# A change to a kernel

A Trainium2 kernel in raw Bass. Each change is traced through the code before it is run; then its result is given, and at the end why.

## The inputs

From the reference program:

~~~python
D_MODEL = 1024
BATCH = 1
SEQ = 2048
DEPTH = 2
CHUNK = 64
N_MIXERS = 2
N_ATTN_LAYERS = (DEPTH + 1) // 2
N_RNN_LAYERS = DEPTH // 2
ATTN_HEADS = 16
ATTN_HEAD_DIM = D_MODEL // ATTN_HEADS
ATTN_WIDTH = ATTN_HEADS * ATTN_HEAD_DIM
Q_BLOCK = 128
RNN_WIDTH = D_MODEL
RNN_BLOCK_WIDTH = 256
RNN_BLOCKS = RNN_WIDTH // RNN_BLOCK_WIDTH
CONV_WIDTH = 4
LRU_C = 8.0
DEEPNORM_ALPHA = (2.0 * DEPTH) ** 0.25
DEEPNORM_BETA = (8.0 * DEPTH) ** -0.25
LN_EPS = 1e-5
kernel_name = "fox_rglru_deepnorm_hybrid"
_drawn_inputs = setup_inputs
def setup_inputs(seed: int = 0) -> dict:
    key = jax.random.key(seed)
    ks = jax.random.split(key, 16)
    nA, nR = N_ATTN_LAYERS, N_RNN_LAYERS
    f32 = jnp.float32
    x = jax.random.normal(ks[0], (BATCH, SEQ, D_MODEL), f32)
    ln_g = 1.0 + 0.02 * jax.random.normal(ks[1], (DEPTH, D_MODEL), f32)
    ln_b = 0.02 * jax.random.normal(ks[2], (DEPTH, D_MODEL), f32)
    attn_w_in = jax.random.normal(ks[3], (nA, D_MODEL, 4 * ATTN_WIDTH + ATTN_HEADS), f32) * D_MODEL ** -0.5
    attn_b_f = jax.random.uniform(ks[4], (nA, ATTN_HEADS), f32, 1.0, 4.0)
    attn_w_out = jax.random.normal(ks[5], (nA, ATTN_WIDTH, D_MODEL), f32) * (ATTN_WIDTH ** -0.5 * DEEPNORM_BETA)
    rnn_w_in = jax.random.normal(ks[6], (nR, D_MODEL, 2 * RNN_WIDTH), f32) * D_MODEL ** -0.5
    rnn_conv_w = jax.random.normal(ks[7], (nR, CONV_WIDTH, RNN_WIDTH), f32) * CONV_WIDTH ** -0.5
    rnn_conv_b = 0.02 * jax.random.normal(ks[8], (nR, RNN_WIDTH), f32)
    rnn_w_a = jax.random.normal(ks[9], (nR, RNN_BLOCKS, RNN_BLOCK_WIDTH, RNN_BLOCK_WIDTH), f32) * RNN_BLOCK_WIDTH ** -0.5
    rnn_b_a = 0.02 * jax.random.normal(ks[10], (nR, RNN_WIDTH), f32)
    rnn_w_i = jax.random.normal(ks[11], (nR, RNN_BLOCKS, RNN_BLOCK_WIDTH, RNN_BLOCK_WIDTH), f32) * RNN_BLOCK_WIDTH ** -0.5
    rnn_b_i = 0.02 * jax.random.normal(ks[12], (nR, RNN_WIDTH), f32)
    a0 = jax.random.uniform(ks[13], (nR, RNN_WIDTH), f32, 0.9, 0.999)
    rnn_lambda = jnp.log(a0) - jnp.log1p(-a0)
    rnn_w_out = jax.random.normal(ks[14], (nR, RNN_WIDTH, D_MODEL), f32) * (RNN_WIDTH ** -0.5 * DEEPNORM_BETA)
    return {
        "x": x, "ln_g": ln_g, "ln_b": ln_b,
        "attn_w_in": attn_w_in, "attn_b_f": attn_b_f, "attn_w_out": attn_w_out,
        "rnn_w_in": rnn_w_in, "rnn_conv_w": rnn_conv_w, "rnn_conv_b": rnn_conv_b,
        "rnn_w_a": rnn_w_a, "rnn_b_a": rnn_b_a, "rnn_w_i": rnn_w_i, "rnn_b_i": rnn_b_i,
        "rnn_lambda": rnn_lambda, "rnn_w_out": rnn_w_out,
    }
def setup_inputs(seed=0):
    import zlib
    import numpy as np
    out = dict(_drawn_inputs(seed))
    spreads = {}
    factors = {'rnn_conv_b': 5.87, 'rnn_b_a': 64.0, 'rnn_b_i': 55.859}
    for name, (base, spread) in spreads.items():
        noise = np.random.default_rng([zlib.crc32(name.encode()), seed]).standard_normal(out[name].shape)
        drawn = base * np.exp(spread * noise) if base else spread * noise
        out[name] = __import__('jax').numpy.asarray(drawn.astype(out[name].dtype))
    for name, factor in factors.items():
        out[name] = (out[name] * factor).astype(out[name].dtype)
    return out
~~~

## The kernel

This version passes the check below. Parts that the changes do not touch are left out, as marked.

~~~python
import itertools
from contextlib import ExitStack
import concourse.bass as bass
from concourse import mybir
P = 128
BANK = 512
ALU = mybir.AluOpType
ACT = mybir.ActivationFunctionType
F32 = mybir.dt.float32
F32R = mybir.dt.float32r
BF16 = mybir.dt.bfloat16
AX_X = mybir.AxisListType.X
# ... lines 13 to 32 left out
def project(nc, stage, x, w, groups, gate_bias=None, cum=None):
# ... lines 34 to 38 left out
    S, D = x.shape
    KC = D // P
    ST = S // P
# ... lines 42 to 44 left out
    RING = 4
# ... lines 46 to 67 left out
    with ExitStack() as ctx:
# ... lines 69 to 117 left out
        def sync(sp, behind):
# ... lines 119 to 132 left out
            def store(t):
# ... lines 134 to 143 left out
                elif kind == "rows":
# ... lines 145 to 192 left out
        def tensor(pe):
            pe.wait_ge(ident_ready, 2)
            def turn(t):
                pe.wait_ge(*slot_sem(t))
                for b in range(2):
                    k = (2 * t + b) % 4
                    wait(pe, high_out, 2 * t + b - 3)
                    wait(pe, low_out, 2 * t + b - 3)
                    for c in range(4):
                        mm = nc.tensor.transpose(tps[k][:, c, :], slot(t)[:, (4 * b + c) * P:(4 * b + c + 1) * P],
                                                 ident[:, :])
                    mm.then_inc(x_turned, 1)
# ... lines 205 to 256 left out
            for t in range(4):
                turn(t)
            for c in range(NS):
                for b in range(4):
                    if b == 3 and c + 1 < NS:
                        turn(4 * c + 7)
# ... lines 263 to 266 left out
                    if b < 3 and c + 1 < NS:
                        turn(4 * c + 4 + b)
# ... lines 269 to 417 left out
        HELD["project"] = {
# ... lines 419 to 425 left out
            "summed": lambda e: (e.wait_ge(f_dve, 6 * NS + 1), e.wait_ge(f_scan, NS)),
# ... lines 427 to 432 left out
def attend(nc, stage, qs, ks, vs, gs, cum, ys):
    pa, ident = HELD.pop("project"), HELD["ident"]
    pa_sync, pa_gpsimd, pa_tensor, pa_scalar, pa_vector = pa["programs"]
    S = qs.shape[2]
# ... lines 437 to 440 left out
    STEPS = 2 * QT
# ... lines 442 to 460 left out
    with ExitStack() as ctx:
# ... lines 462 to 530 left out
        summed = a.sem("summed")
# ... lines 532 to 620 left out
        def gpsimd(pool):
            pa_gpsimd(pool)
            pa["summed"](pool)
# ... lines 624 to 635 left out
            def add_halves(n):
                pool.wait_ge(moved, 2 * n + 2)
                nc.gpsimd.tensor_tensor(att[:, n % AR, :], att[:, n % AR, :], low_sum[:, n % 2, :], ALU.add)\
                    .then_inc(summed, 1)
            def finish(n):
# ... lines 641 to 647 left out
                wait(pool, summed, n + 1)
# ... lines 649 to 657 left out
        def tensor(pe):
            pa_tensor(pe)
            def score(it, s, j):
# ... lines 661 to 664 left out
                elif i == 0 and j == 0:
# ... lines 666 to 675 left out
            def turn(it, s, j):
                if j == 0:
                    wait(pe, probs_ready, it * STEPS + s + 1)
                c = first[s] + j
                wait(pe, low_out, it * CH + c - TB + 1)
                if it == 0 and c == 0:
                    pa["out"](pe)
                for k in range(width(s, j) // P):
                    t0 = (j * PB + k) * P
                    mm = nc.tensor.transpose(tps[c % TB][:, k, :], probs[s % ROWS][:, t0:t0 + P], ident[:, :])
                mm.then_inc(turned, 1)
            def weigh(it, g, lo, hi):
                hp, gh, b = g // GT, g % GT, g % 2
                KT = 2 * gh + 2
                if lo == 0:
# ... lines 691 to 693 left out
                    elif gh == 0:
# ... lines 695 to 710 left out
            def step(it, s, begun):
# ... lines 712 to 723 left out
                for j in range(parts):
                    if order and order[j][0]:
                        turn(t_it, t_s, order[j][1])
                    elif order:
# ... lines 728 to 741 left out
        def scalar(act, beside):
# ... lines 743 to 761 left out
            def move(it, g):
# ... lines 763 to 771 left out
                wait(act, summed, n - 1)
# ... lines 773 to 775 left out
            def step(it, s, begun):
                def at(d, run):
# ... lines 778 to 780 left out
                    elif n < 0 and begun:
# ... lines 782 to 795 left out
        def vector(dve, beside):
# ... lines 797 to 833 left out
            def finish(n):
# ... lines 835 to 841 left out
                dve.wait_ge(summed, n + 1)
# ... lines 843 to 847 left out
            def step(it, s, begun):
                def at(d, run):
# ... lines 850 to 852 left out
                    elif n < 0 and begun:
# ... lines 854 to 890 left out
def recur(nc, stage, us, gs, conv_w, conv_b, w_a, b_a, w_i, b_i, lam, w_out, x1, ln_g, ln_b, out):
# ... lines 892 to 896 left out
    S, D = x1.shape
    ys1 = nc.dram_tensor("y_gated", (2, D, S), F32, kind="Internal").ap()
    KC, ST = D // P, S // P
    NC = S // BANK
    BLOCKS = w_a.shape[0]
    CT = 2
    STEPS = BLOCKS * NC
    STRIPS = 4 * BLOCKS
    TILES = STRIPS * NC
    RING = 4
# ... lines 907 to 924 left out
    turns_after = {4: (0,), 5: (1, 2), 6: (3,), 7: (4,), 8: (5,), 9: (6,), 10: (7,)}
# ... lines 926 to 935 left out
        return strip // 4 * 2 + strip % 2
    def is_gate(strip):
        return strip % 4 >= 2
    def tile_of(strip, c):
        if strip < 2:
            return 2 * c + strip
        return LATE + 2 * c + strip % 2 if strip >= STRIPS - 2 else NC * strip + c
    def chunk_done(c):
        return LATE + 2 * c + 2
    def step_tiles(n):
        if n < STEPS - 4:
            t = NC * (n + 2)
            return (range(t, t + NC), ()) if n < STEPS - 5 else ((t, t + 1), (t + 2, t + 3))
        t = LATE + 2 * (n - STEPS + 4)
        return (t, t + 1), ()
    def load_of(strip):
        return strip + (strip + 1) // 4 - (strip == STRIPS - 1)
    def gate_load_of(j):
        return 5 * j + 3 + (j == BLOCKS - 1)
    with ExitStack() as ctx:
        a = Alloc(nc, ctx, stage)
        xh = a.sb("xh", [P, NC, KC, BANK], F32R)
        with ExitStack() as overlay:
            xl_raw = Alloc(nc, overlay, stage).sb("xl_raw", [P, NC, KC, BANK])
        xl = a.sb("xl", [P, NC, KC, BANK], F32R)
        wst = a.sb("wst", [P, KC, P])
        with ExitStack() as overlay:
            o = Alloc(nc, overlay, stage)
            wh = o.sb("wh", [P, 2, KC, P], F32R)
            wl = o.sb("wl", [P, 2, KC, P], F32R)
        xt1 = a.sb("xt1", [P, RING, D])
        with ExitStack() as overlay:
            o = Alloc(nc, overlay, stage)
            gwh = o.sb("gwh", [P, 2, CT, CT * P], F32R)
            gwl = o.sb("gwl", [P, 2, CT, CT * P], F32R)
        gain = a.sb("gain", [P, D])
        shift = a.sb("shift", [P, D])
        work = a.sb("work", [P, 4, D])
        with ExitStack() as overlay:
            o = Alloc(nc, overlay, stage)
            ya = o.sb("ya", [P, 2, KC, YW], F32R)
            yb = o.sb("yb", [P, 2, KC, YW], F32R)
        with ExitStack() as overlay:
            again = Alloc(nc, overlay, stage).sb("again", [P, RING, D])
        u = a.sb("u", [P, CT, HALO + BANK])
        uc = [a.sb(f"uc{i}", [P, CT, BANK]) for i in range(2)]
        gate = a.sb("gate", [P, CT, BANK])
        uh = a.sb("uh", [P, CT, BANK], F32R)
        ul = a.sb("ul", [P, CT, BANK], F32R)
        stg = a.sb("stg", [P, RING, BANK])
        carry = a.sb("carry", [P, CT])
        rows = a.sb("rows", [NPAR * KT, P])
        par = a.sb("par", [P, NPAR, KT])
        decay = a.sb("decay", [P, KT])
        ndecay = a.sb("ndecay", [P, KT])
        tiny = a.sb("tiny", [P, 8, KT])
        stats = a.sb("stats", [P, 2, DH, 6])
        mean_var = a.sb("mean_var", [P, 2, 2])
        rstd = a.sb("rstd", [P, 2, 2])
        banks = [a.ps(f"banks{i}", [P, 2, BANK]) for i in range(4)]
        r_, i_, a_, q_ = (work[:, k, :].rearrange("p (t s) -> p t s", t=CT) for k in range(4))
        yl, yh = a_.bitcast(F32R), q_.bitcast(F32R)
        def psum(t):
            return banks[t % RING // 2][:, t % 2, :]
        def gps(k, t):
            return banks[2 + k][:, t, :]
# ... lines 1002 to 1007 stand in the diff
        def m_weights(r, l, c, h):
            return chunk((xh, xl)[l], 2 * (1 - r) + c // 4)[:, 2 * (c % 4) + h, :]
        def m_block(r, t, c):
            return chunk(t, 2 * (1 - r) + c // 4)[:, 2 * (c % 4):2 * (c % 4) + 2, :]
        def whole(t, k):
            return chunk(t, k).rearrange("p c s -> p (c s)").rearrange("p (l c s) -> p l c s", l=2, c=KC)
        def m_rows(r, j):
            if r == 0 and j >= 4:
                return (ya, yb)[j % 2][:, :, :, :]
            return whole((xh, xl)[j % 2], 2 * r + j % 4 // 2)
        def residual(r, n):
            return (work, xt1)[r][:, n % RING, :]
        y_first = [a.sem(f"y_first{i}") for i in range(WP)]
        y_loaded = [a.sem(f"y_loaded{i}") for i in range(4)]
        r_loaded = [a.sem(f"r_loaded{i}") for i in range(RING)]
        m_stored = [a.sem(f"m_stored{i}") for i in range(RING)]
        m_loaded = [a.sem(f"m_loaded{i}") for i in range(WP)]
        p_loaded, m_high, m_split, m_products, summed, stat, rooted_rows, inverted, normed, gained, shifted = (
            a.sem(n) for n in ("p_loaded", "m_high", "m_split", "m_products", "summed", "stat", "rooted_rows", "inverted",
                               "normed", "gained", "shifted"))
        last_shifted = a.sem("last_shifted")
        loaded_again = a.sem("loaded_again")
        w_loaded = a.sem("w_loaded")
        rows_loaded = a.sem("rows_loaded")
        u_loaded = a.sem("u_loaded")
        g_loaded = a.sem("g_loaded")
        stored = [a.sem(f"stored{i}") for i in range(RING)]
        y_stored = a.sem("y_stored")
        clear = a.sem("clear")
        par_turned = a.sem("par_turned")
        par_ready = a.sem("par_ready")
        par_act = a.sem("par_act")
        par_own = a.sem("par_own")
        decay_ready = a.sem("decay_ready")
        x_turned = a.sem("x_turned")
        high_out = a.sem("high_out")
        low_out = a.sem("low_out")
        w_high = a.sem("w_high")
        w_split = a.sem("w_split")
        products = a.sem("products")
        evac = a.sem("evac")
        tapped = a.sem("tapped")
        convolved = a.sem("convolved")
        u_split = a.sem("u_split")
        gates = a.sem("gates")
        sig = a.sem("sig")
        decayed = a.sem("decayed")
        squared = a.sem("squared")
        inputs = a.sem("inputs")
        rest = a.sem("rest")
        rooted = a.sem("rooted")
        fed = a.sem("fed")
        scanned = a.sem("scanned")
        carried = a.sem("carried")
        gated = a.sem("gated")
        y_split = a.sem("y_split")
        block = ctx.enter_context(nc.Block())
        def stored_through(engine, t):
            for s in range(RING):
                wait(engine, stored[s], 16 * ((t - s) // RING + 1) if t >= s else 0)
        def features(n):
            return slice(n // NC * CT, n // NC * CT + CT)
        def positions(n, back=0):
            return slice(n % NC * BANK - back, (n % NC + 1) * BANK)
        def column(v, n, t):
            k = n // NC * CT + t
            return v[:, k:k + 1]
        @block.sync
        def _(sp):
# ... lines 1077 to 1086 left out
            def load_residual(r, n):
                sp.dma_start(residual(r, n), m_x[r][n * P:(n + 1) * P, :]).then_inc(r_loaded[n % RING], 16)
            def load_gain(r):
                for v, row in zip((gain, shift), m_ln[r]):
                    sp.dma_start(v[:, :], row.partition_broadcast(P)).then_inc(p_loaded, 16)
            def store_rows(r, n):
                sp.wait_ge(shifted, ST * r + n + 1)
                sp.dma_start(m_out[r][n * P:(n + 1) * P, :], residual(r, n)).then_inc(m_stored[n % RING], 16)
            def load_weights(half):
                sp.wait_ge(products, chunk_done(half))
                for c in range(4 * half, 4 * half + 4):
                    sp.dma_start(m_block(1, xl_raw, c), m_w[1][:, c, :].rearrange("p (h d) -> p h d", h=DH))\
                        .then_inc(m_loaded[c // CP], 16)
            def load_strip(strip):
                col = (D if is_gate(strip) else 0) + row_tile(strip) * P
                wait(sp, w_split, load_of(strip))
                sp.dma_start(wst[:, :, :], w_v[:, :, col:col + P]).then_inc(w_loaded, 16)
            def load_gate_weights(j):
                wait(sp, w_split, gate_load_of(j))
                raws = wst[:, :, :].rearrange("p c f -> p (c f)").rearrange("p (g c d) -> p g c d", g=2, c=CT)
                for g, w in enumerate((w_a, w_i)):
                    sp.dma_start(raws[:, g, :, :], w[j].rearrange("(c p) d -> p c d", p=P)).then_inc(w_loaded, 16)
            def store_tile(t):
                strip, c = place(t)
                dst = gs if is_gate(strip) else us
                f = row_tile(strip) * P
                sp.wait_ge(evac, t + 1)
                sp.dma_start(dst[f:f + P, c * BANK:(c + 1) * BANK], stg[:, t % RING, :]).then_inc(stored[t % RING], 16)
            def load_u(n):
                wait(sp, convolved, n * HALO * CT)
                if n == 0:
                    sp.wait_ge(x_turned, 2 * (KEPT + RING))
                stored_through(sp, tile_of(n // NC * 4 + 1, n % NC))
                if n % NC == 0:
                    sp.dma_start(u[:, :, HALO:], u_v[:, features(n), positions(n)]).then_inc(u_loaded, 16)
                else:
                    sp.dma_start(u[:, :, :], u_v[:, features(n), positions(n, HALO)]).then_inc(u_loaded, 16)
            def load_gate(n):
                wait(sp, y_split, 2 * n)
                stored_through(sp, tile_of(n // NC * 4 + 3, n % NC))
                sp.dma_start(gate[:, :, :], g_v[:, features(n), positions(n)]).then_inc(g_loaded, 16)
            def store_y(n):
                for k, y in enumerate((yh, yl)):
                    sp.wait_ge(y_split, 2 * n + 1 + k)
                    sp.dma_start(y_v[k, :, features(n), positions(n)], raw(y)).then_inc(y_stored, 16)
            def load_first_weights(c):
                sp.dma_start(m_block(0, xl_raw, c), m_w[0][:, c, :].rearrange("p (h d) -> p h d", h=DH))\
                    .then_inc(m_loaded[c // CP], 16)
            def load_first_y(c):
                for j in range(2):
                    sp.dma_start(raw(m_rows(0, j)[:, :, c, :]), m_y[0][:, :, c, j * YW:(j + 1) * YW])\
                        .then_inc(y_first[c // CP], 16)
            def behind(n):
                if n == GROUPS - 15:
                    at["scored"](sp)
                    for c in range(2):
                        load_first_weights(c)
                if n == GROUPS - 12:
                    at["weighed"](sp, GROUPS - at["half"])
                    for c in range(2, 4):
                        load_first_weights(c)
                if n == GROUPS - 8:
                    at["last_scored"](sp)
                    at["stored"](sp, GROUPS - 17)
                    for c in range(4):
                        load_first_y(c)
                if n == GROUPS - 5:
                    at["weighed"](sp, GROUPS)
                    at["turned"](sp)
                    for c in range(4, KC):
# ... lines 1157 to 1167 stand in the diff
            r0 = 0
            for v in (conv_w, conv_b, b_a, b_i, lam):
                src = v.rearrange("k (t p) -> (k t) p", p=P)
                sp.dma_start(rows[r0:r0 + src.shape[0], :], src).then_inc(rows_loaded, 16)
                r0 += src.shape[0]
            load_strip(0)
            for j in range(4, 6):
                load_y(0, j)
            for n in range(ST - RING):
                store_rows(0, n)
                if n < KEPT:
                    sp.wait_ge(x_turned, 2 * n + 2)
                sp.wait_ge(m_stored[n % RING], 16 * (n // RING + 1))
                load_residual(0, n + RING)
                if n == 5:
                    load_strip(1)
                if n in (6, 8):
                    load_y(0, n // 2 + 3)
            sp.wait_ge(m_products, ST - 2)
            for n in range(KEPT, KEPT + RING):
                sp.dma_start(again[:, n % RING, :], x1[n * P:(n + 1) * P, :]).then_inc(loaded_again, 16)
            for n in range(ST - RING, ST):
                store_rows(0, n)
            for t in range(EARLY):
                store_tile(t)
                if t == 3:
                    load_strip(2)
            load_u(0)
            load_gate_weights(0)
            load_strip(3)
            for n in range(STEPS):
                before, behind = step_tiles(n)
                tiles = (*before, *behind)
                new_block = (n + 1) % NC == 0
                if n + 1 < STEPS and not new_block:
                    load_u(n + 1)
                if n == STEPS - 2:
                    load_y(1, 0)
                for k, t in enumerate(tiles):
                    store_tile(t)
                    if k == 0:
                        if n + 1 < STEPS and new_block:
                            load_u(n + 1)
                        if n:
                            load_gate(n - 1)
                        if n + 4 < STRIPS and not new_block:
                            load_strip(n + 4)
                        if n + 4 < STRIPS and new_block:
                            if n + 5 < STRIPS:
                                load_gate_weights((n + 1) // NC)
                            else:
                                load_strip(n + 4)
                    if n and k == min(2, len(tiles) - 1):
                        if n == STEPS - 2:
                            load_y(1, 1)
                        if n == STEPS - 1:
                            for m in range(RING):
                                load_residual(1, m)
                        store_y(n - 1)
                        if n == STEPS - 4 or n == STEPS - 3:
                            load_weights(n - STEPS + 4)
                if n + 4 < STRIPS and new_block:
                    if n + 5 < STRIPS:
                        load_strip(n + 4)
                    else:
                        load_gate_weights((n + 1) // NC)
            load_gate(STEPS - 1)
            for j in range(2, 4):
                load_y(1, j)
            sp.wait_ge(gates, STEPS)
            load_gain(1)
            for n in range(ST - 1):
                store_rows(1, n)
                if n + RING < ST:
                    sp.wait_ge(m_stored[n % RING], 16 * (ST // RING + n // RING + 1))
                    load_residual(1, n + RING)
                if n == 0:
                    store_y(STEPS - 1)
                if n in (1, 3, 4, 5):
                    load_y(1, {1: 4, 3: 5, 4: 6, 5: 7}[n])
            for h in range(DH):
                cols = slice(h * BANK, (h + 1) * BANK)
                sp.wait_ge(last_shifted, h + 1)
                sp.dma_start(m_out[1][(ST - 1) * P:ST * P, cols], residual(1, ST - 1)[:, cols])\
                    .then_inc(m_stored[(ST - 1) % RING], 16)
            for s in range(RING):
                sp.wait_ge(m_stored[s], 16 * (2 * (ST // RING) + (1 if s == (ST - 1) % RING else 0)))
        @block.gpsimd
        def _(pool):
            def scale_rows(r, n):
                m = ST * r + n
                pool.wait_ge(normed, m + 1)
                nc.gpsimd.tensor_tensor(residual(r, n), residual(r, n), gain[:, :], ALU.mult).then_inc(gained, 1)
                pool.wait_ge(gained, m + 1)
                nc.gpsimd.tensor_tensor(residual(r, n), residual(r, n), shift[:, :], ALU.add).then_inc(shifted, 1)
            at_gpsimd(pool)
            pool.wait_ge(p_loaded, 32)
            for n in range(ST):
                scale_rows(0, n)
            pool.wait_ge(x_turned, 2 * (KEPT + RING))
            for j in range(BLOCKS):
                wait(pool, convolved, j * NC * HALO * CT)
                nc.gpsimd.memset(u[:, :, 0:HALO], 0.0).then_inc(clear, 1)
            pool.wait_ge(p_loaded, 64)
            for n in range(ST - 1):
                scale_rows(1, n)
        @block.tensor
        def _(pe):
            def part(r, n, c, halves=range(DH)):
                for h in halves:
                    for k, (l, w) in enumerate(((0, 0), (0, 1), (1, 0))):
                        mm = nc.tensor.matmul(m_psum(r, n)[:, h, :], m_rows(r, n // 2)[:, l, c, n % 2 * P:(n % 2 + 1) * P],
                                              m_weights(r, w, c, h), start=(c == 0 and k == 0),
                                              stop=(c == KC - 1 and k == 2))
                return mm
            def merge_tile(r, n):
                j = n // 2
                pe.wait_ge(y_loaded[j % 4], 16 * (j // 4 + (1 if r or j % 4 >= 2 else 0) + (r * (1 if j % 4 < 2 else 2))))
                if r == 0:
# ... lines 1287 to 1294 stand in the diff
                            mm = part(r, n, c, (h,))
                        mm.then_inc(m_products, 1)
                    return
                for c in range(KC):
                    if r and n == 0:
                        pe.wait_ge(m_split, KC + c + 1)
                    mm = part(r, n, c)
                mm.then_inc(m_products, 1)
            def turn(t):
                if KEPT <= t < KEPT + RING:
                    pe.wait_ge(loaded_again, 16 * RING)
                    src = again[:, t % RING, :]
                else:
                    pe.wait_ge(shifted, t + 1)
                    src = residual(0, t)
                for b in range(2):
                    k = (2 * t + b) % 4
                    wait(pe, high_out, 2 * t + b - 3)
                    wait(pe, low_out, 2 * t + b - 3)
                    for c in range(4):
                        mm = nc.tensor.transpose(tps(k)[:, c, :], src[:, (4 * b + c) * P:(4 * b + c + 1) * P], ident[:, :])
                    mm.then_inc(x_turned, 1)
            def project_tile(t):
                strip, c = place(t)
                pe.wait_ge(w_split, load_of(strip) + 1)
                wait(pe, evac, t - RING + 1)
                if t < RING:
                    pe.wait_ge(summed, ST - 1 + t // 2)
                if t < EARLY:
                    pe.wait_ge(high_out, 8 * c + 8)
                    pe.wait_ge(low_out, 8 * c + 8)
                b = strip % 2
                for k in range(KC):
                    for m, (wt, xt) in enumerate(((wh, xh), (wh, xl), (wl, xh))):
                        mm = nc.tensor.matmul(psum(t), wt[:, b, k, :], chunk(xt, c)[:, k, :],
                                              start=(k == 0 and m == 0), stop=(k == KC - 1 and m == 2))
                mm.then_inc(products, 1)
            def gate_products(n):
                pe.wait_ge(w_split, gate_load_of(n // NC) + 1)
                pe.wait_ge(u_split, 2 * n + 2)
                wait(pe, sig, 2 * CT * n)
                for k in range(2):
                    for t in range(CT):
                        for c in range(CT):
                            for m, (wt, ut) in enumerate(((gwh, uh), (gwh, ul), (gwl, uh))):
                                mm = nc.tensor.matmul(gps(k, t), wt[:, k, c, t * P:(t + 1) * P], ut[:, c, :],
                                                      start=(c == 0 and m == 0), stop=(c == CT - 1 and m == 2))
                mm.then_inc(gates, 1)
            at_tensor(pe)
            for c in range(KC):
                pe.wait_ge(m_split, c + 1)
                pe.wait_ge(y_first[c // CP], 32 * CP)
                for n in range(RING):
                    if c == 0 and n == 0:
                        at["scores_out"](pe)
                        at["low_out"](pe)
                    if c == 0 and n == RING - 1:
                        at["moved"](pe)
                    mm = part(0, n, c)
                    if c == KC - 1:
                        mm.then_inc(m_products, 1)
# ... lines 1356 to 1369 stand in the diff
                    turn(k)
            for n in range(STEPS):
                before, behind = step_tiles(n)
                for t in before:
                    project_tile(t)
                if n == STEPS - 1:
                    merge_tile(1, 0)
                gate_products(n)
                for t in behind:
                    project_tile(t)
            for n in range(1, ST):
                merge_tile(1, n)
        TAP, CB, BA, BI, LAM = 0, CONV_WIDTH, CONV_WIDTH + 1, CONV_WIDTH + 2, CONV_WIDTH + 3
        T_ABS, T_EXP, T_ONE, T_LN, T_DIFF, T_SAME, T_REC, T_SP = range(8)
        @block.scalar
        def _(act):
            def weights_high(r, c):
                act.wait_ge(m_loaded[c // CP], 16 * CP * (r + 1))
                nc.scalar.activation(m_block(r, xh, c), m_block(r, xl_raw, c), ACT.Copy).then_inc(m_high, 1)
            def deviation(r, n):
                act.wait_ge(stat, (ST * r + n + 1) * (DH + 2))
                nc.scalar.activation(rstd[:, n % 2, 0:1], mean_var[:, n % 2, 1:2], ACT.Sqrt).then_inc(rooted_rows, 1)
            def high(t):
                for b in range(2):
                    act.wait_ge(x_turned, 2 * t + b + 1)
                    nc.scalar.activation(chunk(xh, t // 4)[:, 4 * b:4 * b + 4, t % 4 * P:(t % 4 + 1) * P],
                                         tps((2 * t + b) % 4), ACT.Copy).then_inc(high_out, 1)
            def evacuate(t):
                strip, _ = place(t)
                wait(act, stored[t % RING], 16 * (t // RING))
                act.wait_ge(products, t + 1)
                nc.scalar.activation(stg[:, t % RING, :], psum(t), ACT.Silu if is_gate(strip) else ACT.Copy)\
                    .then_inc(evac, 1)
            def tap(n):
                act.wait_ge(u_loaded, 16 * (n + 1))
                wait(act, inputs, n - 1)
                wait(act, u_split, 2 * n - 2)
                for t in range(CT):
                    nc.scalar.activation(uc[n % 2][:, t, :], u[:, t, HALO:], ACT.Identity, bias=column(par[:, CB, :], n, t),
                                         scale=column(par[:, CONV_WIDTH - 1, :], n, t)).then_inc(tapped, 1)
            def nonlinear(n):
                act.wait_ge(gates, n + 1)
                if n == 0:
                    act.wait_ge(decay_ready, 2)
                    act.wait_ge(x_turned, 2 * ST)
                    for s in range(RING):
                        act.wait_ge(m_stored[s], 16 * (ST // RING))
                wait(act, gated, n)
                for k, (v, bias) in enumerate(((r_, BA), (i_, BI))):
                    for t in range(CT):
                        nc.scalar.activation(v[:, t, :], gps(k, t), ACT.Sigmoid, bias=column(par[:, bias, :], n, t))\
                            .then_inc(sig, 1)
                if n == STEPS - 3:
                    for c in range(CP * 2):
                        weights_high(1, c)
                act.wait_ge(sig, 2 * CT * n + CT)
                wait(act, y_stored, 32 * n)
                for t in range(CT):
                    nc.scalar.activation(a_[:, t, :], r_[:, t, :], ACT.Exp, scale=column(ndecay, n, t)).then_inc(decayed, 1)
                act.wait_ge(decayed, 2 * CT * n + CT)
                for t in range(CT):
                    nc.scalar.activation(r_[:, t, :], r_[:, t, :], ACT.Tanh, scale=column(decay, n, t)).then_inc(decayed, 1)
                nc.scalar.activation(q_, a_, ACT.Square).then_inc(squared, 1)
            def root(n):
                act.wait_ge(rest, n + 1)
                nc.scalar.activation(r_, r_, ACT.Sqrt).then_inc(rooted, 1)
# ... lines 1436 to 1441 left out
            for n in range(ST):
                if n == RING + 1:
                    act.wait_ge(par_ready, 1)
# ... lines 1445 to 1447 left out
                if n == RING + 2:
                    act.wait_ge(par_ready, 2)
                    nc.scalar.activation(tiny[:, T_LN, :], tiny[:, T_ONE, :], ACT.Ln).then_inc(par_act, 1)
                for t in turns_after.get(n, ()):
                    high(t)
                deviation(0, n)
            for t in range(EARLY):
                evacuate(t)
                for k in turns_early.get(t, ()):
# ... lines 1457 to 1486 left out
        def _(dve):
# ... lines 1488 to 1497 left out
            def add_rows(r, n):
                m, b = ST * r + n, n % 2
                dve.wait_ge(r_loaded[n % RING], 16 * (m // RING + 1))
                dve.wait_ge(m_products, m + 1)
                row = residual(r, n).rearrange("p (h d) -> p h d", h=DH)
                nc.vector.scalar_tensor_tensor(out=row, in0=row, scalar=ALPHA, in1=m_psum(r, n)[:, :, :],
                                               op0=ALU.mult, op1=ALU.add).then_inc(summed, 1)
                dve.wait_ge(summed, m + 1)
                for h in range(DH):
                    nc.vector.bn_stats(stats[:, b, h, :], row[:, h, :]).then_inc(stat, 1)
                dve.wait_ge(stat, m * (DH + 2) + DH)
                nc.vector.bn_aggr(mean_var[:, b, :], stats[:, b, :, :]).then_inc(stat, 1)
                dve.wait_ge(stat, m * (DH + 2) + DH + 1)
                nc.vector.tensor_scalar(mean_var[:, b, 1:2], mean_var[:, b, 1:2], LN_EPS, None, ALU.add)\
                    .then_inc(stat, 1)
# ... lines 1513 to 1519 left out
            def last_rows():
# ... lines 1521 to 1524 left out
                for h in range(DH):
                    dve.wait_ge(m_products, m + h + 1)
                    nc.vector.scalar_tensor_tensor(out=halves[:, h, :], in0=halves[:, h, :], scalar=ALPHA,
                                                   in1=m_psum(1, n)[:, h, :], op0=ALU.mult, op1=ALU.add).then_inc(summed, 1)
                    dve.wait_ge(summed, m + h + 1)
# ... lines 1530 to 1565 left out
            def convolve(n):
                for k in range(HALO):
                    for t in range(CT):
                        if k == 0:
                            dve.wait_ge(tapped, n * CT + t + 1)
                            if n % NC == 0:
                                dve.wait_ge(clear, n // NC + 1)
                        else:
                            dve.wait_ge(convolved, (n * HALO + k - 1) * CT + t + 1)
# ... lines 1575 to 1577 left out
            def split_u(n):
                dve.wait_ge(convolved, (n + 1) * HALO * CT)
                wait(dve, gates, n)
                nc.vector.tensor_copy(uh[:, :, :], uc[n % 2][:, :, :]).then_inc(u_split, 1)
                dve.wait_ge(u_split, 2 * n + 1)
                nc.vector.tensor_tensor(ul[:, :, :], uc[n % 2][:, :, :], raw(uh[:, :, :]), ALU.subtract).then_inc(u_split, 1)
            def feed(n):
                dve.wait_ge(sig, 2 * CT * (n + 1))
                nc.vector.tensor_tensor(i_, i_, uc[n % 2][:, :, :], ALU.mult).then_inc(inputs, 1)
            def remainder(n):
                dve.wait_ge(squared, n + 1)
                dve.wait_ge(decayed, 2 * CT * (n + 1))
                nc.vector.scalar_tensor_tensor(out=r_, in0=q_, scalar=1.0, in1=r_, op0=ALU.add, op1=ALU.mult)\
                    .then_inc(rest, 1)
            def scan(n):
                dve.wait_ge(rooted, n + 1)
                dve.wait_ge(inputs, n + 1)
                nc.vector.tensor_tensor(i_, i_, r_, ALU.mult).then_inc(fed, 1)
                dve.wait_ge(fed, n + 1)
                if n % NC:
                    dve.wait_ge(carried, n)
                for t in range(CT):
                    nc.vector.tensor_tensor_scan(i_[:, t, :], a_[:, t, :], i_[:, t, :], carry[:, t:t + 1] if n % NC else 0.0,
                                                 ALU.mult, ALU.add).then_inc(scanned, 1)
                dve.wait_ge(scanned, CT * (n + 1))
                nc.vector.tensor_copy(carry[:, :], i_[:, :, BANK - 1:BANK].rearrange("p t s -> p (t s)")).then_inc(carried, 1)
                dve.wait_ge(g_loaded, 16 * (n + 1))
                nc.vector.tensor_tensor(gate[:, :, :], gate[:, :, :], i_, ALU.mult).then_inc(gated, 1)
                dve.wait_ge(gated, n + 1)
                nc.vector.tensor_copy(yh, gate[:, :, :]).then_inc(y_split, 1)
                dve.wait_ge(y_split, 2 * n + 1)
                nc.vector.tensor_tensor(yl, gate[:, :, :], raw(yh), ALU.subtract).then_inc(y_split, 1)
            def parameters():
                own(nc.vector.tensor_scalar(T(T_DIFF), T(T_ONE), -1.0, None, ALU.add))
                own(nc.vector.tensor_scalar(T(T_SAME), T(T_DIFF), 0.0, None, ALU.is_equal))
                own(nc.vector.tensor_tensor(T(T_DIFF), T(T_DIFF), T(T_SAME), ALU.add))
                own(nc.vector.reciprocal(T(T_REC), T(T_DIFF)))
                dve.wait_ge(par_act, 3)
                own(nc.vector.tensor_tensor(T(T_SAME), T(T_LN), T(T_SAME), ALU.add))
                own(nc.vector.tensor_tensor(T(T_REC), T(T_REC), T(T_SAME), ALU.mult))
                own(nc.vector.tensor_tensor(T(T_REC), T(T_REC), T(T_EXP), ALU.mult))
                own(nc.vector.tensor_scalar(T(T_SP), par[:, LAM, :], -1.0, 0.0, ALU.mult, ALU.max))
                own(nc.vector.tensor_tensor(T(T_SP), T(T_SP), T(T_REC), ALU.add))
                nc.vector.tensor_scalar(decay[:, :], T(T_SP), LRU_C, None, ALU.mult).then_inc(decay_ready, 1)
                nc.vector.tensor_scalar(ndecay[:, :], T(T_SP), -LRU_C, None, ALU.mult).then_inc(decay_ready, 1)
            def beside(s):
                if s >= 2 * ST - 4:
                    weights_low(0, s - 2 * ST + 4)
            at_vector(dve, beside)
            for c in range(4, KC):
                weights_low(0, c)
            for n in range(ST):
                add_rows(0, n)
                if n == RING:
                    dve.wait_ge(par_turned, 1)
                    nc.vector.tensor_copy(par[:, :, :], gps(1, 1)[:, 0:NPAR * KT].rearrange("p (k t) -> p k t", k=NPAR))\
                        .then_inc(par_ready, 1)
                if n == RING + 1:
                    dve.wait_ge(par_act, 2)
                    nc.vector.tensor_scalar(T(T_ONE), T(T_EXP), 1.0, None, ALU.add).then_inc(par_ready, 1)
                    dve.wait_ge(par_ready, 2)
                for t in turns_after.get(n, ()):
                    low(t)
                norm_rows(0, n)
                if n in (7, 10):
                    split_strip((n - 7) // 3)
                if n == 12:
                    parameters()
            for t in range(EARLY):
                for k in turns_early.get(t, ()):
                    low(k)
            split_strip(2)
            dve.wait_ge(shifted, ST)
            split_gate_weights(0)
            convolve(0)
            for n in range(STEPS):
# ... lines 1654 to 1660 stand in the diff
                    feed(n - 1)
                    if n == STEPS - NC:
                        split_gate_weights(BLOCKS - 1)
                    if n == STEPS - 2:
                        for c in range(CP * 2):
                            weights_low(1, c)
# ... lines 1667 to 1677 stand in the diff
            add_rows(1, 1)
            scan(STEPS - 1)
            norm_rows(1, 1)
            for n in range(2, ST - 1):
                add_rows(1, n)
                norm_rows(1, n)
            last_rows()
_INS = ["x", "ln_g", "ln_b", "attn_w_in", "attn_b_f", "attn_w_out", "rnn_w_in", "rnn_conv_w", "rnn_conv_b",
        "rnn_w_a", "rnn_b_a", "rnn_w_i", "rnn_b_i", "rnn_lambda", "rnn_w_out"]
def build(nc, t, out):
    _, S, D = t["x"].shape
    x = t["x"].rearrange("b s d -> (b s) d")
    out = out.rearrange("b s d -> (b s) d")
    def dram(name, shape):
        return nc.dram_tensor(name, shape, F32, kind="Internal").ap()
    qs, ks, ys = (dram(n, (2, D, S)) for n in ("q_halves", "k_halves", "y_halves"))
    vs = dram("v_halves", (S, HEADS, 2 * HEAD_DIM))
    gs, us = dram("gate_path", (D, S)), dram("u_path", (D, S))
    cum = dram("forget_sums", (4, HEADS, S))
    x1 = dram("x1", (S, D))
    n = D // STRIP
    project(nc, "pa", x, t["attn_w_in"][0], [("split", 0, n, qs), ("split", D, n, ks), ("rows", 2 * D, n, vs),
                                              ("silu", 3 * D, n, gs)], t["attn_b_f"][0], cum)
    attend(nc, "at", qs, ks, vs, gs, cum, ys)
    merge(nc, "ma", ys, t["attn_w_out"][0], x, t["ln_g"][0], t["ln_b"][0], x1)
    project(nc, "pr", x1, t["rnn_w_in"][0], [("plain", 0, n, us), ("silu", D, n, gs)])
    recur(nc, "re", us, gs, t["rnn_conv_w"][0], t["rnn_conv_b"], t["rnn_w_a"][0], t["rnn_b_a"], t["rnn_w_i"][0],
          t["rnn_b_i"], t["rnn_lambda"], t["rnn_w_out"][0], x1, t["ln_g"][1], t["ln_b"][1], out)
def kernel(**inputs):
    import numpy as _np
    import concourse.bacc as _bacc
    from concourse import mybir as _mybir
    from concourse.bass_utils import run_bass_kernel_spmd as _run
    nc = _bacc.Bacc("TRN2", target_bir_lowering=False, num_devices=1)
    arrays, args = {}, {}
    for name in _INS:
        v = _np.ascontiguousarray(inputs[name])
        arrays[f"in_{name}"] = v
        args[name] = nc.dram_tensor(f"in_{name}", v.shape, _mybir.dt.from_np(v.dtype), kind="ExternalInput").ap()
    out = nc.dram_tensor("out", inputs["x"].shape, F32, kind="ExternalOutput").ap()
    build(nc, args, out)
    r = _run(nc, [arrays], core_ids=[0])
    return r.results[0]["out"]
~~~

## The check

Each version is built for the chip and then run in the instruction-level simulator with its race detector on. The run must end, and the outputs must be finite and agree with the reference within bounds. A version can fail by a data race, a semaphore race, a deadlock, NaN or inf, wrong values, a read of memory that it has not written, or a refusal by the build. The simulator fills memory that was never written with NaN and refuses most reads of bytes that still belong to an earlier tile.

## Change 1, to the kernel above

~~~diff
--- before.py
+++ after.py
@@ -1002,6 +1002,8 @@
         def tps(k):
             return gps(k // 2, k % 2).rearrange("p (c t) -> p c t", c=4)
         def m_psum(r, n):
+            if r and n > 2:
+                return banks[(2, 3, 1, 0)[(n - 3) % 4]]
             return banks[n if r == 0 and n < 4 else n % 2]
         def chunk(t, k):
             return t[:, ((2, 3, 0, 1) if t is xh else (0, 1, 3, 2))[k], :, :]
@@ -1157,11 +1159,11 @@
                         load_first_weights(c)
                         if c < KC - 1:
                             load_first_y(c)
-                    for m in range(RING):
-                        load_residual(0, m)
             at_sync(sp, behind)
             at["stored"](sp, GROUPS - 1)
             load_first_y(KC - 1)
+            for m in range(RING):
+                load_residual(0, m)
             load_gain(0)
             for j in range(2, 4):
                 load_y(0, j)
@@ -1287,8 +1289,12 @@
                     pe.wait_ge(summed, (n - 4 if n < 6 else n - 2) + 1)
                 elif n < 2:
                     pe.wait_ge(evac, LATE + 2 * NC - 2 + 2 * n)
+                elif n == 2:
+                    pe.wait_ge(summed, ST + 1)
+                elif n < 5:
+                    pe.wait_ge(sig, 2 * CT * STEPS)
                 else:
-                    pe.wait_ge(summed, ST + n - 1)
+                    pe.wait_ge(summed, ST + n - 3)
                 if r and n == ST - 1:
                     for h in range(DH):
                         for c in range(KC):
@@ -1356,14 +1362,16 @@
             for n in range(RING, ST):
                 merge_tile(0, n)
                 if n == RING:
+                    pe.wait_ge(summed, RING - 1)
+                for t in turns_after.get(n, ()):
+                    if t == 1:
+                        pe.wait_ge(par_ready, 1)
+                    turn(t)
+                if n == RING:
                     pe.wait_ge(rows_loaded, 80)
                     pe.wait_ge(summed, RING)
                     nc.tensor.transpose(gps(1, 1)[:, 0:NPAR * KT], rows[:, :], ident[0:NPAR * KT, 0:NPAR * KT])\
                         .then_inc(par_turned, 1)
-                for t in turns_after.get(n, ()):
-                    if t == 1:
-                        pe.wait_ge(par_ready, 1)
-                    turn(t)
             for t in range(EARLY):
                 project_tile(t)
                 for k in turns_early.get(t, ()):
@@ -1654,7 +1662,8 @@
                 if n == STEPS - 1:
                     for c in range(CP * 2, KC):
                         weights_low(1, c)
-                split_u(n)
+                if n + 2 != STEPS:
+                    split_u(n)
                 if n + 3 < STRIPS:
                     split_strip(n + 3)
                 if n:
@@ -1667,11 +1676,14 @@
                     remainder(n - 1)
                 if n + 1 < STEPS:
                     convolve(n + 1)
+                if n + 3 == STEPS:
+                    split_u(n + 1)
+                if n + 1 == STEPS:
+                    add_rows(1, 0)
                 if n:
                     scan(n - 1)
                 if (n + 1) % NC == 0 and n + 1 < STEPS - NC:
                     split_gate_weights((n + 1) // NC)
-            add_rows(1, 0)
             norm_rows(1, 0)
             feed(STEPS - 1)
             remainder(STEPS - 1)
~~~

### Trace

1. The diff, in order.
   - `m_psum`: for `r=1`, `n>2`, tiles rotate over `banks` 2, 3, 1, 0.
   - Sync: the four `load_residual(0, m)` into `work` move from `behind` to after `load_first_y(KC - 1)`.
   - `merge_tile`: the r=1 waits change for n=2, n=3 and 4, and n≥5.
   - Tensor, first merge: `turn(0)` now precedes the parameter transpose, behind `summed` 3.
   - Vector: `split_u(14)` moves from trip 14 to trip 13, after `convolve(14)`.
   - Vector: `add_rows(1, 0)` moves into trip 15, before `scan(14)`.

2. Sizes: S=2048 gives ST=16, NC=4, STEPS=16, KC=8, RING=4, CT=2. Strips 14 and 15 of four tiles each are last, and `step_tiles(15)` must end at tile 63, so LATE=56.

3. PSUM map. n=0,1,2 use `banks` 0, 1, 0; n=3..15 use 2,3,1,0,2,3,1,0,2,3,1,0,2. Each tile is [P,2,512] fp32, two hardware banks.
   - n=0 waits `evac` 62, so tiles 60 and 61 have left `banks[0]`. n=1 waits 64, so 62 and 63 have left `banks[1]`.
   - n=2 waits `summed` 17, which is `add_rows(1,0)` (m=16).
   - n=3,4 enter the gate banks behind `sig` 64: four sigmoids a step times 16, so every read of `gps` is complete.
   - n=5 waits 18 (n=1 read), n=6 waits 19 (n=2 read), n=7 waits 20 (n=3 read), n=15 waits 28 (n=11 read). Every tile waits for the previous user of its bank.
   - `last_rows` reads through `m_psum(1, n)`, the same map; its two halves lie in separate hardware banks. The Trainium skill's PSUM page makes two engines in one bank and quadrant an error, and no such overlap remains.

4. Do the looser waits let PE overrun an SBUF operand? `merge_tile` still waits on `y_loaded`; the refills are in `load_y`, whose body is left out. PE issue order and the `m_products` count do not change, and the skill states that matmuls start and complete in program order.

5. The residual loads move later on the sync queue, behind all the waits that guarded them and `at["stored"]` as well. Their count on each `r_loaded` is unchanged, one load each. `add_rows(0,0)` also needs `m_products`, and that already needs the last `load_first_y`, issued just before. The loads wait on nothing themselves, so no cycle appears.

6. `turn(0)` first. It writes `tps(0)` and `tps(1)`, both in `banks[2]`. That set last held merge tile 2, read by `add_rows(0,2)`; `summed` 3 covers it. The transpose goes to `gps(1,1)` in `banks[3]`, behind `summed` 4, which covers tile 3.
   - `turn(0)` waits `shifted` 1: `norm_rows(0,0)` in DVE trip 0 and the Pool scaling, neither needing the parameters.
   - DVE waits `par_turned` in trip 4 after `add_rows(0,4)`, whose `merge_tile(0,4)` is already issued. `turn(1)`, reaching `gps(1,1)`, still waits `par_ready` 1. No cycle.

7. Early `split_u(14)`. Does it overwrite `uh` and `ul` under `gate_products(13)`? Its `wait(dve, gates, n)` is `gates` 14, that product's completion. It reads `uc[0]` after `convolved` 90, the full `convolve(14)`. `u_split` goes 27, 28 at trip 13's own split, then 29, 30, matching `2 * n + 1` = 29. Trip 14 skips it, and trip 15 gives 31, 32. No split is lost or repeated.

8. Can DVE now hang there, since `scan(12)` stands behind `gates` 14? PE needs `u_split` 28 (already done in trip 13), `sig` 52 and tiles 58 and 59.
   - `sig` 52 is `nonlinear(12)`, behind `gated` 12 from `scan(11)`, done in trip 12.
   - Tiles 58 and 59 need `evac` 55 and 56. ACT must issue those before `nonlinear(13)`, because that waits `gates` 14, as it did before.
   - Sync blocks on `store_y(12)` only after `store_tile(59)`. Evacuating 55 needs tile 51 stored, long before. `tap(14)` needs `inputs` 13 and `u_split` 26, both earlier on DVE.
   The path never passes through `scan(12)`.

9. Early `add_rows(1,0)`. It waits `r_loaded[0]` = 80 and `m_products` 17. The load is issued by sync in trip 15 at k=1, after `store_tile(63)` and before `store_y(14)`. So it needs `evac` 64 and `load_gate(14)`, which waits `y_split` 28 from `scan(13)`.
   - Could ACT evacuate tile 63 only after `nonlinear(15)`, which waits `gated` 15 from `scan(14)`? The ACT loop is left out. Yet the printed `wait(act, y_stored, 32 * n)` in `nonlinear(15)` needs `store_y(14)`, which sync issues after `store_tile(63)`. The passing order therefore has `evacuate(63)` ahead of `nonlinear(15)`.
   - ACT's `root(14)`, if ahead of that evacuation, needs `remainder(14)`, which trip 15 issues before `add_rows(1,0)`.
   - `merge_tile(1,0)` needs `m_split` 16; the last `weights_low` calls are earlier in trip 15. It needs `evac` 62, and stands ahead of `gate_products(15)` on PE. `load_y(1,0)` sits in sync ahead of `store_y(13)`, so it cannot need step 14's output.
   The cycle does not form.

10. Memory for that move. `xt1` is 16 KiB and shares bytes with `wh` plus `wl` (8 KiB each). The load into it follows `evac` 64, so all products from those weights are complete. `add_rows` otherwise writes `stats`, `mean_var` slot 0 and its `xt1` row; `scan(14)` uses `i_`, `a_`, `r_`, `q_` (as `yh`), `gate` and `carry`. Nothing is shared. `stat` runs 65..68 as its waits ask, and m=17 comes after. Inside `add_rows` each same-engine read waits on `summed` or `stat`.

11. Tail. `merge_tile(1,3)` waits `sig` 64, then `nonlinear(15)`, then `scan(14)`, then `add_rows(1,0)`, then `merge_tile(1,0)`, already issued on PE. `feed(15)` also waits `sig` 64, without needing n=3. `store_y(15)` follows `store_rows(1,0)`, needing only row 0, so y columns of the last chunk still arrive after `scan(15)`. `add_rows(1,1)` before `scan(15)` needs `merge_tile(1,1)`, free after `evac` 64.

12. No operand is new in kind and no allocation grows. The riskiest access is `add_rows(1,0)` ahead of `scan(14)`, kept from a cycle by `evacuate(63)` standing ahead of `nonlinear(15)`, which step 9 inferred from the existing `y_stored` wait there. The new bank rotation is closed by `sig` 64 and `summed` ST+n−3. What remains uncertain is the unseen ACT loop and `load_y`. The forecast is a pass.

Verdict before the run: it passes the check (chance of passing: 88 in 100).

### Result

The version passed the check.

## Why change 1 passed

A near version failed with a data race:

~~~text
PsumBankConflict: PSUM bank conflict (core 0): PE WRITE(re_banks2) and the earlier DVE READ(re_banks2) both use PSUM bank 4, partitions 0-31, and nothing orders them: the earlier instruction is DVE instruction #1810 and engine PE is only synchronized with DVE instructions through #1802.
[cut]
~~~

From that version to this one:

~~~diff
--- before.py
+++ after.py
@@ -1362,4 +1362,6 @@
             for n in range(RING, ST):
                 merge_tile(0, n)
+                if n == RING:
+                    pe.wait_ge(summed, RING - 1)
                 for t in turns_after.get(n, ()):
                     if t == 1:
~~~

The place most easily broken is `turn(0)`, now issued right after `merge_tile(0, 4)`. It transposes into `tps(0)` and `tps(1)`, which `gps(k // 2, k % 2)` puts in the two halves of `banks[2]`. The bank set's previous use was merge tile 2, which `add_rows(0, 2)` reads through `m_psum(r, n)` in the instruction that raises `summed` to 3.

The other waits do not reach that far. `merge_tile(0, 4)` waits for `summed` 1, and `turn(0)` itself waits for `shifted` 1, which concerns row 0 only. Before the change, the transposes came after the parameter transpose and its `pe.wait_ge(summed, RING)`, that is 4. The move put that wait behind them, so the added `pe.wait_ge(summed, RING - 1)`, that is 3, now orders the read.

The near version lacks only that wait. Its message reports a PE write of `re_banks2` against an earlier DVE read of `re_banks2`, with PE synchronized only through DVE #1802 while the read is #1810. The message does not name the functions; likely they are `turn(0)` and `add_rows(0, 2)`. The rule comes from the message, and the Trainium skill's PSUM page agrees: two engines on one bank and quadrant must be ordered. A chip run of either version: not run.

The trace in hindsight. The forecast was right. Step 6 decided it: `turn(0)` writes `banks[2]`, last read by `add_rows(0,2)`, and `summed` 3 covers that read. The near version's message shows the need for this wait.

Step 4 has false words: "PE issue order and the `m_products` count do not change". The change puts `turn(0)` ahead of the parameter transpose on PE; the order of the merge tiles and the `m_products` count are what stay the same. Step 1 is also wrong to list n=2 among the changed r=1 waits: the old `ST + n - 1` gave 17 there, and the new `ST + 1` is 17 too.

Steps 4, 8, 9 and 12 touch left-out lines, `load_y` or the ACT loop. Step 9 inferred the place of `evacuate(63)` from the passing kernel's waits. The pass settles, in the simulator, that those lines cause no hang or race here.

To carry over. When PE writes into a PSUM bank are moved ahead of another instruction, check whether that instruction's semaphore wait also covered the bank's last DVE reader, and whether a wait before the moved writes still reaches that reader's count.
